# A change to a kernel

A Trainium2 kernel in raw Bass. Each change is traced through the code before it is run; then its result is given, and at the end why.

## The inputs

From the reference program:

~~~python
D_MODEL = 1024
BATCH = 1
SEQ = 256
DEPTH = 2
HEAD_DIM = 64
QBLOCK = 128
ROPE_THETA = 10000.0
PLE_DIM = 256
LN_EPS = 1e-5
RMS_EPS = 1e-6
NEG = -1e30
BIG = 1e30
A_HEADS = 8
IDX_HEADS = 8
IDX_DIM = 64
DSA_TOPK_MAX = 256
B_HEADS = 8
CMP_LEN = 32
CMP_STRIDE = 16
SEL_LEN = 32
SEL_BLOCKS_MAX = 8
WINDOW = 512
C_HEADS = 16
FORGET_BIAS_INIT = 3.0
N_EXPERTS = 64
TOP_K = 8
N_GROUPS = 8
TOPK_GROUPS = 4
D_EXPERT = 256
ROUTED_SCALE = 2.5
EXPERT_BLOCK = 256
N_EVEN = (DEPTH + 1) // 2
N_ODD = DEPTH // 2
ALPHA = (2.0 * DEPTH) ** 0.25
BETA = (8.0 * DEPTH) ** -0.25
MIX_A = A_HEADS * HEAD_DIM
MIX_B = B_HEADS * HEAD_DIM
MIX_EVEN = MIX_A + MIX_B
MIX_ODD = C_HEADS * HEAD_DIM
EVEN_SPLITS = (MIX_A, HEAD_DIM, HEAD_DIM, IDX_HEADS * IDX_DIM, IDX_DIM, IDX_HEADS, MIX_B, 6 * HEAD_DIM, 3 * B_HEADS)
EVEN_COLS = sum(EVEN_SPLITS)
ODD_SPLITS = (MIX_ODD, MIX_ODD, MIX_ODD, C_HEADS)
ODD_COLS = sum(ODD_SPLITS)
kernel_name = 'hybrid_dsa_nsa_fox_moe_trunk'
~~~

The reference program's inputs, by name, type and shape:

~~~text
x: float32 [1, 256, 1024]
p: float32 [2, 1, 256, 256]
ev_w_in: float32 [1, 1024, 2144]
ev_b_gate: float32 [1, 24]
ev_cmp_pos_k: float32 [1, 32, 64]
ev_cmp_w1_k: float32 [1, 2048, 64]
ev_cmp_w2_k: float32 [1, 64, 64]
ev_cmp_pos_v: float32 [1, 32, 64]
ev_cmp_w1_v: float32 [1, 2048, 64]
ev_cmp_w2_v: float32 [1, 64, 64]
ev_w_o: float32 [1, 1024, 1024]
od_w_in: float32 [1, 1024, 3088]
od_b_f: float32 [1, 16]
od_w_o: float32 [1, 1024, 1024]
ln1_g: float32 [2, 1024]
ln1_b: float32 [2, 1024]
ln2_g: float32 [2, 1024]
ln2_b: float32 [2, 1024]
router_w: float32 [2, 1024, 64]
router_bias: float32 [2, 64]
exp_w1: float32 [2, 64, 1024, 256]
exp_w3: float32 [2, 64, 1024, 256]
exp_w2: float32 [2, 64, 256, 1024]
sh_w1: float32 [2, 1024, 256]
sh_w3: float32 [2, 1024, 256]
sh_w2: float32 [2, 256, 1024]
ple_w_gate: float32 [2, 1024, 1024]
ple_w_proj: float32 [2, 256, 1024]
ple_norm_g: float32 [2, 1024]
~~~

## The kernel

This version passes the check below. Parts that the changes do not touch are left out, as marked.

~~~python
from contextlib import ExitStack
import numpy as np
import concourse.bass as bass
from concourse import mybir
ALU = mybir.AluOpType
ACT = mybir.ActivationFunctionType
F32 = mybir.dt.float32
F32R = mybir.dt.float32r
BF16 = mybir.dt.bfloat16
AX_X = mybir.AxisListType.X
P = 128
D = 1024
DC = D // P
# ... lines 14 to 16 left out
HD = 64
# ... lines 18 to 28 left out
CMP_LEN = 32
CMP_STRIDE = 16
N_CMP = (SEQ - CMP_LEN) // CMP_STRIDE + 1
CMP_PAD = 16
NE = 64
# ... lines 34 to 41 left out
ODD_COLS = 3 * D + FOX_HEADS
SLOTS = 64
PAIRS = NE // 2
OCTETS = NE // 8
OSLOT = 8 * SLOTS
TILE_SLOTS = SLOTS // NT
RING = 4
SLOT = 6144
PIECE = 512
UNROLL = 4
# ... lines 52 to 65 left out
def constant_table():
# ... lines 67 to 76 left out
    last = np.arange(N_CMP) * CMP_STRIDE + CMP_LEN - 1
    for c in range(NT):
# ... lines 79 to 81 left out
        ok[:, :N_CMP] = last[None, :] <= (c * P + r)[:, None]
        t[:, C_CBIAS + CMP_PAD * c:C_CBIAS + CMP_PAD * (c + 1)] = np.where(ok, 0.0, NEG)
        t[:, C_CVALID + CMP_PAD * c:C_CVALID + CMP_PAD * (c + 1)] = ok
    t[:N_CMP, C_CCOS:C_CCOS + 32] = cos[last]
    t[:N_CMP, C_CSIN:C_CSIN + 32] = sin[last]
# ... lines 87 to 95 left out
def build_trunk(nc, a, out):
    with ExitStack() as ctx:
# ... lines 98 to 100 left out
        def sem(name):
            if name not in sems:
                sems[name] = ctx.enter_context(nc.semaphore(name))
            return sems[name]
        ps = ctx.enter_context(nc.psum_tensor("ps", [P, 8, 512], F32))
        ring = sb("ring", RING, SLOT)
        const = sb("const", C_END)
        x_tok = sb("x_tok", NT, D)
# ... lines 109 to 114 left out
        y_hi = nc.alloc_sbuf_tensor_at("y_hi", [P, D], F32R, offset=qkT_at)
        y_lo = nc.alloc_sbuf_tensor_at("y_lo", [P, D], F32R, offset=qkT_at + 4 * D)
        x_lo = nc.alloc_sbuf_tensor_at("x_lo", [P, NT, D], F32R, offset=qkT_at + 8 * D)
# ... lines 118 to 124 left out
        x_hi = nc.alloc_sbuf_tensor_at("x_hi", [P, NT, D], F32R, offset=xT_at)
        gates_bf = nc.alloc_sbuf_tensor_at("gates_bf", [P, NT, 3, NE], BF16, offset=proj_at + 4 * DC * OSLOT)
        ident_bf = ctx.enter_context(nc.sbuf_tensor("ident_bf", [P, P], BF16))[:, :]
        causal_bf = ctx.enter_context(nc.sbuf_tensor("causal_bf", [P, P], BF16))[:, :]
        o_tok = sb("o_tok", NT, D)
        gb_row = sb("gb_row", 2, D)
        router_w = sb("router_w", DC, NE)
        router_b = sb("router_b", NE)
# ... lines 133 to 138 left out
        gates = sb("gates", NT, NE)
# ... lines 140 to 154 left out
        v_fox = proj[:, :, :].rearrange("p t n -> p (t n)")[:, 0:NT * D].rearrange("p (t n) -> p t n", t=NT)
# ... lines 156 to 158 left out
        aug_q = proj_flat[:, NT * D:NT * D + 8 * SEQ].rearrange("p (h n) -> p h n", h=8)
# ... lines 160 to 171 left out
        gate_rest = rows[:, 136:136 + NT * NE].rearrange("p (t e) -> p t e", t=NT)
# ... lines 173 to 202 left out
        def static_item(parts, release):
            items.append((parts, release))
        def piece(w, c0, c1):
            n = c1 - c0
            return ((0, DC * n), (DC, n), w.rearrange("(p c) n -> p c n", c=DC)[:, :, c0:c1])
        def piece_by_head(w, c0, c1):
            n = c1 - c0
            return ((0, DC * n), (DC, n), w.rearrange("(c p) n -> p c n", c=DC)[:, :, c0:c1])
        proj_pieces = {
            0: [(512, 1024), (1024, 1536), (1536, 2048), (2048, EVEN_COLS), (0, 512)],
            1: [(3 * D, ODD_COLS)] + [(c, c + PIECE) for c in range(0, 3 * D, PIECE)],
        }
        first_item = {}
        shared_item = {}
        for L in range(DEPTH):
            w_in = a["ev_w_in"][0] if L % 2 == 0 else a["od_w_in"][0]
            w_o = a["ev_w_o"][0] if L % 2 == 0 else a["od_w_o"][0]
            first_item[L] = len(items)
            for n, (c0, c1) in enumerate(proj_pieces[L % 2]):
                static_item([piece(w_in, c0, c1)], ("proj_mm", L, n))
            for n in range(2):
                static_item([piece_by_head(w_o, n * PIECE, (n + 1) * PIECE)], ("wo_mm", L, n))
            shared_item[L] = len(items)
            items.append(("shared", ("shared_down", L, 0)))
            for e in range(NE):
                items.append(("expert", ("exp_down", L, e)))
            static_item([((0, 2 * D), (2, D), a["ple_w_proj"][L].rearrange("(p c) n -> p c n", c=2))], ("ple_mm", L, 0))
            for n in range(2):
                static_item([piece(a["ple_w_gate"][L], n * PIECE, (n + 1) * PIECE)], ("ple_mm", L, 1 + n))
        def release_value(rel):
            what, L, n = rel
            if what == "proj_mm":
                return sem(f"proj_mm{L}"), NT * (n + 1)
            if what == "wo_mm":
                return sem(f"wo_mm{L}"), 2 * (NT - 1) + n + 1
            if what == "shared_down":
                return sem("shared_down"), NT * (L + 1)
            if what == "exp_down":
                return sem("exp_down"), L * PAIRS + n // 2 + 1
            return sem(f"ple_mm{L}"), NT * 2 + n if n else NT
        loaded, down_loaded_at = [], []
        total, down_total = [0] * RING, [0] * RING
        for k, (parts, (_, _, e)) in enumerate(items):
# ... lines 246 to 252 stand in the diff
        down_loaded = [sem(f"down_loaded{s}") for s in range(RING)]
        w1_loaded = [sem(f"w1_loaded{s}") for s in range(RING)]
        def slot_view(k, n, c):
            return ring[:, k % RING, 0:c * n].rearrange("p (c n) -> p c n", c=c)
        def wait_item(eng, k):
            eng.wait_ge(w_loaded[k % RING], loaded[k])
            if items[k][0] == "shared":
                eng.wait_ge(down_loaded[k % RING], down_loaded_at[k])
                eng.wait_ge(w1_loaded[k % RING], down_loaded_at[k])
        UP_N = DC * FE
        DOWN0 = 2 * UP_N
        def ffn_views(slot):
            w1 = ring[:, slot, 0:UP_N].rearrange("p (c f) -> p c f", c=DC)
            w3 = ring[:, slot, UP_N:2 * UP_N].rearrange("p (c f) -> p c f", c=DC)
            w2 = ring[:, slot, DOWN0:DOWN0 + 2 * D].rearrange("p (c n) -> p c n", c=2)
            return w1, w3, w2
        def by_f(h, t):
            return h.rearrange("p (f n) -> p f n", f=2)[:, :, t * P:(t + 1) * P]
        QKT_BATCHES = [((5, 6, 7, 8), 0), ((9,), 2), ((10, 11, 12, 13), 0), ((4,), 2), ((14, 15), 3), ((0, 1, 2, 3), 5)]
        def proj_bank(j, t):
            return 6 + t if j == 4 else 4 + (2 * j + t) % 4
        def rope_views(t, src, n, dst):
            to = o_tok if src == QA else roped
            if src == KS:
                return (proj[:, t, KS:KS + 4 * HD].rearrange("p (n q h k) -> p n q h k", n=2, q=2, h=2)[:, :, 0],
                        roped[:, t, dst * HD:(dst + 4) * HD].rearrange("p (n q h k) -> p n q h k", n=2, q=2, h=2)[:, :, 0],
                        const[:, C_COS + 32 * t:C_COS + 32 * t + 32], const[:, C_SIN + 32 * t:C_SIN + 32 * t + 32])
            return (proj[:, t, src:src + n * HD].rearrange("p (n h k) -> p n h k", n=n, h=2),
                    to[:, t, dst * HD:(dst + n) * HD].rearrange("p (n h k) -> p n h k", n=n, h=2),
                    const[:, C_COS + 32 * t:C_COS + 32 * t + 32], const[:, C_SIN + 32 * t:C_SIN + 32 * t + 32])
        def rope(eng, step, src, dst, cs, sn, tmp, rows_=P):
            n = src.shape[1]
            c = cs.unsqueeze(1).unsqueeze(1)
            s = sn.unsqueeze(1).to_broadcast([rows_, n, 32])
            tmp = tmp[0:rows_, 0:n * 32].rearrange("p (n k) -> p n k", n=n)
            step(eng.tensor_tensor(tmp, src[:, :, 1, :], s, ALU.mult))
            step(eng.tensor_tensor(dst, src, c.to_broadcast([rows_, n, 2, 32]), ALU.mult))
            step(eng.tensor_tensor(dst[:, :, 0, :], dst[:, :, 0, :], tmp, ALU.subtract))
            step(eng.tensor_tensor(tmp, src[:, :, 0, :], s, ALU.mult))
            return eng.tensor_tensor(dst[:, :, 1, :], dst[:, :, 1, :], tmp, ALU.add)
        UNITS = {0: [(what, t, g) for what, t in (("sel", 0), ("win", 0), ("sel", 1), ("dsa", 0), ("win", 1), ("dsa", 1))
                     for g in range(2)],
                 1: [("fox", t, g) for t in range(NT) for g in range(4)]}
        FIRST_UNIT = (0, len(UNITS[0]))
        OUTS = {0: [(7, 0, 3, 4), (6, 0, 7, 0), (7, 1, 9, 4), (6, 1, 11, 0)],
                1: [(6, 0, 1, 0), (7, 0, 3, 4), (6, 1, 5, 0), (7, 1, 7, 4)]}
        CMP_STEP = (6, 12)
        FIRST_SCORES = (1, 2)
        def out_bank(what, g):
            return (6 if g < 2 else 7) if what == "fox" else (6 if what == "dsa" else 7)
        BRANCH = {"sel": (20, 28, VS), "win": (20, 30, VW), "dsa": (0, 8, VA)}
        def n_keys(t):
            return (t + 1) * P
        def unit_slots(g):
            return [4 * g + 2 * j + parity for parity in range(2) for j in range(2)]
        @block.sync
        def _(sp):
            rows_of = "(p c) f -> p (c f)"
            def up_load(slot, w1, w3):
                gate_load(slot, w1)
                lin_load(slot, w3)
            def gate_load(slot, w1):
                sp.dma_start(ring[:, slot, 0:UP_N], w1.rearrange(rows_of, c=DC)).then_inc(w1_loaded[slot], 16)
            def lin_load(slot, w3):
                sp.dma_start(ring[:, slot, UP_N:2 * UP_N], w3.rearrange(rows_of, c=DC)).then_inc(w_loaded[slot], 16)
            def down_load(slot, w2):
                sp.dma_start(ring[:, slot, DOWN0:DOWN0 + 2 * D], w2.rearrange(rows_of, c=2)).then_inc(down_loaded[slot], 16)
            def ffn_load(slot, w1, w3, w2):
                up_load(slot, w1, w3)
                down_load(slot, w2)
            def over_load(L, e):
                up = rows_of
                done = sem(f"over_loaded{L}")
                sp.dma_start(ring[:, 0, 0:UP_N], a["exp_w1"][L, e].rearrange(up, c=DC)).then_inc(done, 16)
                sp.dma_start(ring[:, 0, UP_N:2 * UP_N], a["exp_w3"][L, e].rearrange(up, c=DC)).then_inc(done, 16)
                sp.dma_start(ring[:, 0, DOWN0:DOWN0 + 2 * D], a["exp_w2"][L, e].rearrange(up, c=2)).then_inc(done, 16)
            sp.dma_start(x_tok[:, 0, :], a["x"][0, 0:P, :]).then_inc(sem("x_loaded0"), 16)
            sp.dma_start(ident, a["const"][:, C_ID:C_ID + P]).then_inc(sem("ident_loaded"), 16)
            for L in range(DEPTH):
                k = first_item[L]
                e0 = shared_item[L] + 1
                end = e0 + NE + 3
                while k < end:
# ... lines 336 to 354 stand in the diff
                        with sp.If(flag > 0):
                            sp.wait_ge(sem("exp_down"), (L + 1) * PAIRS)
                            over_load(L, 0)
                            with sp.Fori(1, NE) as e:
                                sp.wait_ge(sem(f"over_added{L}"), e)
                                over_load(L, e)
                            sp.wait_ge(sem(f"over_added{L}"), NE)
                        continue
                    if k >= RING:
                        sp.wait_ge(*release_value(items[k - RING][1]))
                    parts = items[k][0]
                    if parts == "shared":
                        ffn_load(k % RING, a["sh_w1"][L], a["sh_w3"][L], a["sh_w2"][L])
                    elif parts == "expert":
                        e = k - e0
                        ffn_load(k % RING, a["exp_w1"][L, e], a["exp_w3"][L, e], a["exp_w2"][L, e])
                    elif k == 0:
                        (_, (c, n), src), = parts
                        for c0 in (0, 2):
                            sp.dma_start(slot_view(k, n, c)[:, c0:c0 + 2, :], src[:, c0:c0 + 2, :]).then_inc(sem(f"first_rows{c0}"), 16)
                        sp.dma_start(x_tok[:, 1, :], a["x"][0, P:SEQ, :]).then_inc(sem("x_loaded1"), 16)
                        sp.dma_start(slot_view(k, n, c)[:, DC // 2:DC, :], src[:, DC // 2:DC, :]).then_inc(w_loaded[0], 16)
                    else:
                        for (lo, hi), (c, n), src in parts:
                            sp.dma_start(slot_view(k, n, c), src).then_inc(w_loaded[k % RING], 16)
                    if k == 0:
                        sp.dma_start(const[:, P:C_END], a["const"][:, P:C_END]).then_inc(sem("const_loaded"), 16)
                    k += 1
            for t in range(NT):
                for half in range(2):
                    sp.wait_ge(sem(f"ple_out{DEPTH - 1}"), 2 * t + half + 1)
                    cols = slice(half * PIECE, (half + 1) * PIECE)
                    sp.dma_start(out[0, t * P:(t + 1) * P, cols], x_tok[:, t, cols]).then_inc(sem("out_stored"), 16)
            sp.wait_ge(sem("out_stored"), 32 * NT)
        @block.gpsimd
        def _(pool):
            pool.memset(small[:, 0:1024], 0.0).then_inc(sem("small_zero"), 1)
            pool.wait_ge(w_loaded[1], loaded[1])
# ... lines 393 to 418 left out
                pool.dma_start(gb_row[:, 1, :], a[b][L].partition_broadcast(P)).then_inc(sem("gb_loaded"), 16)
            load_layer(0)
            steps = [0]
            def step(ins):
                steps[0] += 1
                ins.then_inc(sem("pool_step"), 1)
                pool.wait_ge(sem("pool_step"), steps[0])
            pool.wait_ge(sem("const_loaded"), 16)
            for n, (src, heads, dst) in enumerate(((KA, 1, 8), (QB, 8, 20), (KS, 2, 28), (QA, 8, 0))):
                if src == QA:
                    pool.wait_ge(sem("cmp_h"), 1)
                for t in range(NT):
                    pool.wait_ge(sem(f"proj_t{t}_0"), (1, 3, 4, 5)[n])
                    ins = rope(pool, step, *rope_views(t, src, heads, dst), rope_tmp[:, :])
                    if t < NT - 1:
                        step(ins)
                ins.then_inc(sem("roped"), 1)
                pool.wait_ge(sem("roped"), n + 1)
            for L in range(DEPTH):
                if L:
                    load_layer(L)
                for v, (what, t, g) in enumerate(UNITS[L % 2]):
                    K = n_keys(t)
                    pool.wait_ge(sem("sc_coef"), FIRST_UNIT[L] + v + 1)
                    part = scores[:, v % 4, 0:4 * K].rearrange("p (s k) -> p s k", s=4)
                    pool.tensor_tensor(part, part, coef[:, v % 4, :].unsqueeze(2).to_broadcast([P, 4, K]), ALU.mult)\
                        .then_inc(sem("sc_scaled"), 1)
                for t in range(NT):
                    pool.wait_ge(sem("ln1_out"), NT * L + t + 1)
                    lo = x_lo[:, t, :].rearrange("p (c n) -> p n c", c=DC)
                    x_t = x_tok[:, t, :].rearrange("p (n c) -> p n c", c=DC)
                    step(pool.tensor_copy(lo, x_t))
                    step(pool.tensor_tensor(lo, x_t, lo, ALU.subtract))
                pool.memset(sel_bf[:, :, :], 0.0).then_inc(sem("sel_bf_zero"), 1)
                pool.wait_ge(sem("shared_up"), NT * (L + 1))
                for t in range(NT):
                    pool.tensor_copy(x_hi[:, t, :].rearrange("p (c n) -> p n c", c=DC),
                                     x_tok[:, t, :].rearrange("p (n c) -> p n c", c=DC)).then_inc(sem("x_split"), 1)
# ... lines 457 to 462 stand in the diff
        def _(pe):
            def transpose_tile(src, t):
                for c in range(DC):
                    ins = pe.transpose(ps[:, 2 * t + c // 4, (c % 4) * P:(c % 4 + 1) * P],
                                       src[:, t, c::DC], ident)
                    if t == 0 and c == DC // 2 - 1:
                        ins.then_inc(sem("xT_tp_half"), 1)
                ins.then_inc(sem("xT_tp"), 1)
            def wait_chunk(j, t, c):
                if c == 0 and t == 0:
                    pe.wait_ge(sem("xT_half"), j + 1)
                elif c == (DC // 2 if t == 0 else 0):
                    wait_tile("xT", j, t)
            def wait_tile(name, j, t):
                pe.wait_ge(sem(name + "_act"), NT * j + t + 1)
                if t > 0:
                    pe.wait_ge(sem(name + "_dve"), (NT - 1) * j + t)
            def unit_scores(L, u):
                what, t, g = UNITS[L % 2][u]
                K = n_keys(t)
                if u >= 2:
                    pe.wait_ge(sem("sc_exp"), FIRST_UNIT[L] + u - 1)
                for j in range(2):
                    heads = [(unit_slots(g)[2 * half + j], slice(HD * half, HD * half + HD),
                              ps[:, 2 * (u % 2) + half, j * K:(j + 1) * K]) for half in range(2)]
                    for h, r, o in heads:
                        q0, k0, _ = BRANCH.get(what, (0, 2 * 8 + 2 * (h // 2), None))
                        ins = pe.matmul(o, qkT[r, (q0 + h) // 2 if what != "fox" else h // 2, t * P:(t + 1) * P],
                                        qkT[r, k0 // 2, 0:K], start=j == 0, stop=False, skip_group_check=True)
                    if what == "fox":
                        for h, r, o in heads:
                            ins = pe.matmul(o, aug_q[r, h // 2, t * P:(t + 1) * P], aug_k[r, 0:K],
                                            start=False, stop=False, skip_group_check=True)
                if u == 0 and L == 0:
                    pe.wait_ge(sem("causal_cast"), 1)
                if what == "dsa":
                    pe.wait_ge(sem("selected"), t + 1)
# ... lines 500 to 592 left out
            def wo(L, t, n, chunks):
                k = shared_item[L] - 2 + n
                if t == 0 and 0 in chunks:
                    wait_item(pe, k)
                w = slot_view(k, PIECE, DC)
# ... lines 598 to 602 left out
            for L in range(DEPTH):
                if L % 2 == 0:
# ... lines 605 to 607 left out
                    def project_first():
                        c0, c1 = proj_pieces[0][0]
                        w = slot_view(0, c1 - c0, DC)
                        def chunks(t, first, last):
                            for c in range(first, last):
# ... lines 613 to 633 left out
                    def index_scores(batch):
                        if batch == 0:
                            pe.wait_ge(sem("qkT_copied"), 2)
                        for n in range(4 * batch, 4 * batch + 4):
                            t, h = n // HEADS, n % HEADS
                            r = slice(HD * (h % 2), HD * (h % 2) + HD)
# ... lines 640 to 651 left out
                    def compressed_hidden(part):
                        if part == 0:
                            pe.wait_ge(sem("cmp_blk"), 1)
                        for l in range(8 * part, 8 * part + 8):
                            for half in range(2):
                                r = slice(HD * half, HD * half + HD)
# ... lines 658 to 723 left out
                else:
# ... lines 725 to 727 left out
                    for t in range(NT):
# ... lines 729 to 737 left out
                        w = slot_view(kq, PIECE, DC)
# ... lines 739 to 748 left out
                    for j in range(1, 4):
                        k = first_item[L] + 1 + j
                        wait_item(pe, k)
                        w = slot_view(k, PIECE, DC)
# ... lines 753 to 766 left out
                    for j in range(2):
                        k = first_item[L] + 5 + j
                        wait_item(pe, k)
                        w = slot_view(k, PIECE, DC)
                        for t in range(NT):
                            last = j == 1 and t == NT - 1
                            if last:
# ... lines 774 to 776 left out
                            for c in range(DC):
                                if last and c % 4 == 0:
# ... lines 779 to 785 left out
                ks = shared_item[L]
# ... lines 787 to 804 left out
                def down_all(slot, tiles=range(NT)):
                    _, _, w2 = ffn_views(slot)
                    for t in tiles:
                        for half in range(2):
                            for f in range(2):
                                ins = pe.matmul(ps[:, 2 * t + half, :], h_all[:, f * SEQ + t * P:f * SEQ + (t + 1) * P],
                                                w2[:, f, half * PIECE:(half + 1) * PIECE], start=(f == 0), stop=(f == 1))
                    return ins
                def router(t, L=L):
# ... lines 814 to 816 left out
                    for c in range(DC):
                        ins = pe.matmul(ps[:, 6 + t, 0:NE], xT[:, c, t * P:(t + 1) * P], router_w[:, c, :],
# ... lines 819 to 824 left out
                wait_item(pe, ks)
                wait_tile("xT", 3 * L + 1, 0)
                up_tile(ks % RING, 0, between).then_inc(sem("shared_up"), 1)
                wait_tile("xT", 3 * L + 1, 1)
                router(1)
                up_tile(ks % RING, 1, None).then_inc(sem("shared_up"), 1)
                pe.wait_ge(sem("shared_h"), NT * L + 1)
                down_all(ks % RING, [0]).then_inc(sem("shared_down"), 1)
                pe.wait_ge(sem("router_dve"), NT * (L + 1))
                for t in range(NT):
                    ins = pe.matmul(ps[:, 6 + t, 0:NE], const[:, C_TRI:C_TRI + P], chosen[:, t, :], start=True, stop=True)
                ins.then_inc(sem("place_mm"), 1)
                pe.wait_ge(sem("shared_h"), NT * L + 2)
                down_all(ks % RING, [1]).then_inc(sem("shared_down"), 1)
                M0 = L * PAIRS
                O0 = L * OCTETS
                def gather(o, j, bank=0, halves=(0, 1)):
                    if j == 0:
                        pe.wait_ge(sem("sel_built"), o + (O0 + 1))
                    for c in halves:
                        by_tile = ps[:, bank + c, :].rearrange("p (e t s) -> p e t s", e=8, t=NT)
                        for t in range(NT):
                            for part in (x_hi, x_lo):
                                ins = pe.matmul(by_tile[:, :, t, :], part[:, t, (2 * j + c) * P:(2 * j + c + 1) * P],
                                                sel[:, t, :].rearrange("p (e s) -> p e s", e=8),
                                                start=(part is x_hi), stop=(part is x_lo), skip_group_check=True)
                    if 1 in halves:
                        ins.then_inc(sem("gathered"), 1)
                def sel_transpose(m, o, u, first=False):
                    if u == 0:
                        pe.wait_ge(sem("sel_bf_built"), o + (O0 + 1))
                    if not first:
                        pe.wait_ge(sem("hT_copied"), m + M0)
                    own = slice(u * P, u * P + P)
                    for t in range(NT):
                        pe.transpose(ps[:, 3, t * HD:(t + 1) * HD].bitcast(BF16), sel_bf[:, t, own], ident_bf)
                    for t in range(NT):
                        cols = slice(2 * m, 2 * m + 2) if isinstance(m, int) else bass.ds(2 * m, 2)
                        ins = pe.matmul(ps[:, 3, SEQ:SEQ + 6], sel_bf[:, t, own], gates_bf[:, t, :, cols],
                                        start=(t == 0), stop=(t == NT - 1))
                    ins.then_inc(sem("selT_tp"), 1)
                def exp_up(m, o, odd, u, par, first):
                    if not first:
                        pe.wait_ge(sem("exp_h"), m + M0)
                    views = [ffn_views((ks + 1 + 2 * par + b) % RING) for b in range(2)]
                    for w in range(2):
                        for b in range(2 if m < 2 else 1):
                            k = ks + 1 + 2 * par + b
                            if w == 0:
                                pe.wait_ge(w1_loaded[k % RING], 16 * (m // 2) + down_loaded_at[k])
                            else:
                                pe.wait_ge(w_loaded[k % RING], 16 * (m // 2) + loaded[k])
                        for c in range(DC):
                            if u == 0 and w == 0 and c % 2 == 0:
                                pe.wait_ge(sem("xe_copied"), 4 * o + (4 * O0 + c // 2 + 1))
                            for b in range(2):
                                ins = pe.matmul(ps[b * SLOTS:(b + 1) * SLOTS, 2, w * FE:(w + 1) * FE],
                                                xe(odd, c)[:, u * P + b * SLOTS:u * P + (b + 1) * SLOTS],
                                                views[b][w][:, c, :],
                                                start=(c == 0), stop=(c == DC - 1))
                        ins.then_inc(sem("exp_gate") if w == 0 else sem("exp_up"), 1)
                def h_transpose(m):
                    pe.wait_ge(sem("exp_h"), m + (M0 + 1))
                    pe.wait_ge(sem("selT_copied"), m + (M0 + 1))
                    for f in range(2):
                        ins = pe.transpose(ps[:, 3, f * P:(f + 1) * P], h_exp[:, f::2], ident)
                    ins.then_inc(sem("hT_tp"), 1)
# ... lines 892 to 903 stand in the diff
                                                hT[:, f, b * SLOTS:(b + 1) * SLOTS],
                                                views[b][:, f, half * PIECE:(half + 1) * PIECE], start=(f == 0), stop=(f == 1))
                        if by_half and half == 0:
                            ins.then_inc(sem("down_half"), 1)
                    ins.then_inc(sem("exp_down"), 1)
                def scatter(m, t, par, first, bank=6):
                    if t == 0:
                        pe.wait_ge(sem("y_split"), m + (M0 + 1))
                    if bank == 0:
                        pe.wait_ge(sem("y_added"), 2 * m + 2 * M0)
                    elif not (first and t == 0):
                        pe.wait_ge(sem("y_added"), 2 * m + (2 * M0 + t))
                    for half in range(2):
                        for part in (y_hi, y_lo):
                            ins = pe.matmul(ps[:, bank + half, :], selT[:, par, t * P:(t + 1) * P],
                                            part[:, half * PIECE:(half + 1) * PIECE],
                                            start=(part is y_hi), stop=(part is y_lo))
                    ins.then_inc(sem("scattered"), 1)
                def pe_step(m, o, odd, u, gather_next=True, selT_next=True, scatter_last=True, first=False):
                    par = u % 2
                    exp_up(m, o, odd, u, par, first and M0 == 0)
                    if scatter_last:
                        scatter(m - 1, 0, 1 - par, M0 == 0 and isinstance(m, int) and m == 1)
                    if gather_next:
                        pe.wait_ge(sem("xe_copied"), 4 * o + (4 * O0 + 4 + u))
                        gather(o + 1, u, halves=(0, 1) if scatter_last else (0,))
                    h_transpose(m)
                    if gather_next and not scatter_last:
                        gather(o + 1, u, halves=(1,))
                    if scatter_last:
                        scatter(m - 1, 1, 1 - par, False, bank=6 if gather_next else 0)
                    if selT_next:
                        sel_transpose(m + 1, o + 1 if u == 3 else o, (u + 1) % 4)
                    exp_down(m, par, first and M0 == 0, by_half=not selT_next)
                pe.wait_ge(sem("x_split"), NT * (L + 1))
                gather(0, 0, bank=4)
                pe.wait_ge(sem("shared_added"), NT * L + 1)
                gather(0, 1, bank=0)
# ... lines 942 to 960 left out
                for u in range(4):
                    if u == 1:
                        pe.wait_ge(sem("pT_done"), L + 1)
                    pe_step(PAIRS - 4 + u, OCTETS - 1, False, u, gather_next=False, selT_next=u < 3)
                pe.wait_ge(sem("over_flag"), L + 1)
                flag = pe.value_load(over_int[0:1, 0:1], min_val=0, max_val=1)
                pe.wait_ge(sem("y_added"), 2 * (M0 + PAIRS - 1))
                for half in range(2):
                    if half == 0:
                        pe.wait_ge(sem("y_split_half"), L + 1)
                    else:
                        pe.wait_ge(sem("y_split"), M0 + PAIRS)
                    for t, bank in ((0, 6), (1, 2)):
                        for part in (y_hi, y_lo):
                            ins = pe.matmul(ps[:, bank + half, :], selT[:, 1, t * P:(t + 1) * P],
                                            part[:, half * PIECE:(half + 1) * PIECE],
                                            start=(part is y_hi), stop=(part is y_lo))
                        ins.then_inc(sem("scattered_half") if half == 0 else sem("scattered"), 1)
                with pe.If(flag > 0):
                    pe.wait_ge(sem("y_added"), 2 * (M0 + PAIRS))
# ... lines 981 to 986 left out
                    with pe.Fori(0, NE) as e:
# ... lines 988 to 991 left out
                    pe.wait_ge(sem(f"over_added{L}"), NE)
                kp = ks + 1 + NE
                pe.wait_ge(sem("pT_done"), L + 1)
                wait_item(pe, kp)
                w = slot_view(kp, D, 2)
                for t in range(NT):
                    if t == 1:
                        pe.wait_ge(sem("y_added"), 2 * (M0 + PAIRS) - 1)
                    for half in range(2):
                        for c in range(2):
                            ins = pe.matmul(ps[:, 4 + 2 * t + half, :], ple_pT[:, c, t * P:(t + 1) * P],
                                            w[:, c, half * PIECE:(half + 1) * PIECE], start=(c == 0), stop=(c == 1))
# ... lines 1004 to 1006 left out
                for t in range(NT):
                    for n in range(2):
# ... lines 1009 to 1013 left out
                        w = slot_view(kp + 1 + n, PIECE, DC)
# ... lines 1015 to 1021 left out
        def _(act):
# ... lines 1023 to 1032 left out
            def attention(L):
                units = UNITS[L % 2]
                U, B = len(units), FIRST_UNIT[L]
                for u in range(U + 4):
# ... lines 1037 to 1058 left out
                    for n, (bank, t, last, c0) in enumerate(OUTS[L]):
                        if n % 2 == 0 and u == last + 4:
                            act.wait_ge(sem("pv_mm"), B + last + 1)
# ... lines 1062 to 1076 left out
            for L in range(DEPTH):
# ... lines 1078 to 1080 left out
                if L % 2 == 0:
# ... lines 1082 to 1097 left out
                    def duplicate(name, need, src):
                        act.wait_ge(sem(name), need)
                        if src == 28:
                            two = roped[:, :, src * HD:(src + 4) * HD].rearrange("p t (n q d) -> p t n q d", n=2, q=2)
                            act.activation(two[:, :, :, 1], two[:, :, :, 0], ACT.Copy).then_inc(sem("dup"), 1)
# ... lines 1103 to 1128 left out
                else:
# ... lines 1130 to 1139 left out
                    for j in range(2):
                        act.wait_ge(sem(f"proj_mm{L}"), NT + 8 + 2 * j + 1)
                        act.activation(v_fox[:, 0, j * PIECE:(j + 1) * PIECE], ps[:, 4 + 2 * j, :], ACT.Copy)\
# ... lines 1143 to 1151 left out
                for t in range(NT):
                    act.wait_ge(sem("router_mm"), NT * L + t + 1)
                    act.activation(sig[:, t, :], ps[:, 6 + t, 0:NE], ACT.Exp, scale=-1.0).then_inc(sem("router_e"), 1)
# ... lines 1155 to 1162 left out
                M0 = L * PAIRS
                def later(m, n):
                    return M0 > 0 or not isinstance(m, int) or m >= n
                O0 = L * OCTETS
                def xe_copy(o, odd, j, bank=0):
                    act.wait_ge(sem("gathered"), 4 * o + (4 * O0 + j + 1))
                    if j == 0 and later(o, 2):
                        act.wait_ge(sem("exp_up"), 4 * o + (M0 - 4))
                    act.activation(xe_two(odd, 2 * j), ps[:, bank:bank + 2, :], ACT.Copy).then_inc(sem("xe_copied"), 1)
                def silu(m):
                    act.wait_ge(sem("exp_up"), m + (M0 + 1))
# ... lines 1174 to 1176 left out
                def hT_copy(m):
                    act.wait_ge(sem("hT_tp"), m + (M0 + 1))
                    if later(m, 1):
                        act.wait_ge(sem("exp_down"), m + M0)
                    act.activation(hT, ps[:, 3, 0:2 * P].rearrange("p (f n) -> p f n", f=2), ACT.Copy).then_inc(sem("hT_copied"), 1)
                def selT_copy(m, par):
# ... lines 1183 to 1187 left out
                    act.activation(selT[:, par, :], ps[:, 3, 0:SEQ // 2].bitcast(BF16), ACT.Copy)
                    for b in range(2):
                        rows_b = slice(b * SLOTS, (b + 1) * SLOTS)
                        ins = act.activation(gate_parts[rows_b], ps[rows_b, 3, SEQ + b:SEQ + 6:2], ACT.Copy,
                                             accum_out=slot_gate[rows_b, par:par + 1])
                    ins.then_inc(sem("selT_copied"), 1)
                def y_high(m):
                    act.wait_ge(sem("exp_down"), m + (M0 + 1))
# ... lines 1196 to 1198 left out
                def y_high_by_half(m):
                    act.wait_ge(sem("scattered"), 2 * m + 2 * M0)
                    act.wait_ge(sem("down_half"), L + 1)
                    act.activation(y_hi[:, 0:PIECE], ps[:, 4, :], ACT.Copy).then_inc(sem("y_high_half"), 1)
                    act.wait_ge(sem("exp_down"), m + (M0 + 1))
                    act.activation(y_hi[:, PIECE:D], ps[:, 5, :], ACT.Copy).then_inc(sem("y_high"), 1)
# ... lines 1205 to 1220 left out
                with act.Fori(0, OCTETS // 2 - 1) as i:
# ... lines 1222 to 1226 left out
                for u in range(3):
                    act_step(PAIRS - 4 + u, OCTETS - 1, False, u, gather_next=False)
                act.wait_ge(sem("over_flag"), L + 1)
                flag = act.value_load(over_int[0:1, 0:1], min_val=0, max_val=1)
                act_step(PAIRS - 1, OCTETS - 1, False, 3, gather_next=False, selT_next=False)
                with act.If(flag > 0):
# ... lines 1233 to 1237 left out
                    with act.Fori(0, NE) as e:
# ... lines 1239 to 1243 left out
                for t in range(NT):
                    act.wait_ge(sem(f"ple_mm{L}"), t + 1)
                    act.activation(roped[:, t, 0:D], ps[:, 4 + 2 * t:6 + 2 * t, :], ACT.Square,
# ... lines 1247 to 1251 left out
                for t in range(NT):
                    for half in range(2):
                        act.wait_ge(sem(f"ple_mm{L}"), NT + 2 * t + half + 1)
                        act.wait_ge(sem("ple_sq"), NT * (L + 1))
                        act.activation(roped[:, t, half * PIECE:(half + 1) * PIECE], ps[:, 2 * t + half, :], ACT.Sigmoid)\
                           .then_inc(sem("ple_sig"), 1)
        @block.vector
        def _(dve):
# ... lines 1260 to 1306 left out
            def attention(L):
                units = UNITS[L % 2]
                U, B = len(units), FIRST_UNIT[L]
                for u in range(U + 4):
# ... lines 1311 to 1340 left out
                    for n, (bank, t, last, c0) in enumerate(OUTS[L]):
                        if n % 2 == 1 and u == last + 4:
                            dve.wait_ge(sem("pv_mm"), B + last + 1)
# ... lines 1344 to 1353 left out
            def layer_norm(L, which, other):
                j = 3 * L + which - 1
                summed = x_tok if which == 1 else y_acc
                for t in range(NT):
                    for half in range(2):
                        xs = summed[:, t, half * PIECE:(half + 1) * PIECE]
# ... lines 1360 to 1374 left out
            for L in range(DEPTH):
# ... lines 1376 to 1380 left out
                if L % 2 == 0:
# ... lines 1382 to 1388 left out
                    def compressed_blocks():
# ... lines 1390 to 1393 left out
                        for half in range(2):
                            rows_l = slice(half * CMP_STRIDE, (half + 1) * CMP_STRIDE)
# ... lines 1396 to 1460 left out
                else:
# ... lines 1462 to 1485 left out
                    for j in range(2):
# ... lines 1487 to 1489 left out
                        dve.tensor_copy(v_fox[:, 1, j * PIECE:(j + 1) * PIECE], ps[:, 4 + 2 * j + 1, :])\
# ... lines 1491 to 1530 left out
                for t in range(NT):
                    ins = dve.tensor_tensor(place[:, t, :], ps[:, 6 + t, 0:NE], chosen[:, t, :], ALU.mult)
# ... lines 1533 to 1536 left out
                M0 = L * PAIRS
                def later(m, n):
                    return M0 > 0 or not isinstance(m, int) or m >= n
                O0 = L * OCTETS
                def one_hot(dst, o):
                    cols = slice(8 * o, 8 * o + 8) if isinstance(o, int) else bass.ds(8 * o, 8)
                    for t in range(NT):
                        own = (dst[:, t, :].rearrange("p (e s) -> p e s", e=8) if dst is sel else
                               dst[:, t, :].rearrange("p (e t s) -> p e t s", e=8, t=NT)[:, :, t, :])
                        ins = dve.tensor_tensor(own, place[:, t, cols].unsqueeze(2).to_broadcast([P, 8, TILE_SLOTS]),
# ... lines 1547 to 1564 left out
                def gate_h(m, par):
# ... lines 1566 to 1569 left out
                    dve.scalar_tensor_tensor(h_exp, h_silu, slot_gate[:, par:par + 1], ps[:, 2, FE:2 * FE], ALU.mult, ALU.mult)\
# ... lines 1571 to 1584 left out
                def y_low_by_half(m):
                    dve.wait_ge(sem("y_high_half"), L + 1)
                    dve.tensor_tensor(y_lo[:, 0:PIECE], ps[:, 4, :], y_hi[:, 0:PIECE], ALU.subtract).then_inc(sem("y_split_half"), 1)
                    dve.wait_ge(sem("y_high"), m + (M0 + 1))
                    dve.tensor_tensor(y_lo[:, PIECE:D], ps[:, 5, :], y_hi[:, PIECE:D], ALU.subtract).then_inc(sem("y_split"), 1)
                def add_last(t, half, bank):
                    ys = y_acc[:, t, half * PIECE:(half + 1) * PIECE]
# ... lines 1592 to 1594 left out
                    else:
                        dve.wait_ge(sem("scattered"), 2 * (M0 + PAIRS - 1) + t + 1)
                        dve.tensor_tensor(ys, ps[:, bank + half, :], ys, ALU.add).then_inc(sem("y_added"), 1)
                        dve.wait_ge(sem("y_added"), 2 * (M0 + PAIRS - 1) + t + 1)
                def stats_of(t, half):
                    seq(dve.bn_stats(stats[:, t, half, :], y_acc[:, t, half * PIECE:(half + 1) * PIECE]))
                def dve_step(m, o, u, build=True, build_bf=True, add=True, second=6):
# ... lines 1602 to 1608 left out
                    if isinstance(m, int) and m == PAIRS - 1:
# ... lines 1610 to 1612 left out
                    if isinstance(m, int) and PAIRS - 3 <= m < PAIRS - 1:
                        add_residual(m - (PAIRS - 3), m)
# ... lines 1615 to 1627 left out
                with dve.Fori(1, OCTETS - 2) as o:
                    for u in range(4):
                        dve_step(4 * o + u, o, u)
                for u in range(4):
                    dve_step(PAIRS - 8 + u, OCTETS - 2, u, build=False)
                for u in range(3):
                    dve_step(PAIRS - 4 + u, OCTETS - 1, u, build=False, build_bf=False, second=0)
                dve.wait_ge(sem("over_flag"), L + 1)
                flag = dve.value_load(over_int[0:1, 0:1], min_val=0, max_val=1)
                dve_step(PAIRS - 1, OCTETS - 1, 3, build=False, build_bf=False, second=0)
# ... lines 1638 to 1643 left out
                with dve.If(flag > 0):
                    with dve.Fori(0, NE) as e:
# ... lines 1646 to 1648 left out
                        for t in range(NT):
                            ins = dve.scalar_tensor_tensor(y_acc[:, t, :], ps[:, 2 * t:2 * t + 2, :].rearrange("p b n -> p (b n)"),
                                                           gates_over[:, t, bass.ds(e, 1)], y_acc[:, t, :], ALU.mult, ALU.add)
                        ins.then_inc(sem(f"over_added{L}"), 1)
                    dve.wait_ge(sem(f"over_added{L}"), NE)
                    for half in range(2):
                        dve.bn_stats(stats[:, 0, half, :], y_acc[:, 0, half * PIECE:(half + 1) * PIECE])                           .then_inc(sem(f"over_added{L}"), 1)
                    dve.wait_ge(sem(f"over_added{L}"), NE + 2)
# ... lines 1657 to 1659 left out
                for t in range(NT):
                    dve.wait_ge(sem("ple_sq"), NT * L + t + 1)
                    rsqrt(ple_ss[:, t:t + 1], 1.0 / D, RMS_EPS)
# ... lines 1663 to 1666 left out
                for t in range(NT):
                    for half in range(2):
                        cols = slice(half * PIECE, (half + 1) * PIECE)
                        dve.wait_ge(sem("ple_sig"), 2 * NT * L + 2 * t + half + 1)
                        seq(dve.tensor_tensor(y_acc[:, t, cols], y_acc[:, t, cols], roped[:, t, cols], ALU.mult))
                        dve.tensor_tensor(x_tok[:, t, cols], x_tok[:, t, cols], y_acc[:, t, cols], ALU.add)\
                           .then_inc(sem(f"ple_out{L}"), 1)
_INS = ['x', 'p', 'ev_w_in', 'ev_b_gate', 'ev_cmp_pos_k', 'ev_cmp_w1_k', 'ev_cmp_w2_k', 'ev_cmp_pos_v',
        'ev_cmp_w1_v', 'ev_cmp_w2_v', 'ev_w_o', 'od_w_in', 'od_b_f', 'od_w_o', 'ln1_g', 'ln1_b', 'ln2_g', 'ln2_b',
        'router_w', 'router_bias', 'exp_w1', 'exp_w3', 'exp_w2', 'sh_w1', 'sh_w3', 'sh_w2', 'ple_w_gate',
        'ple_w_proj', 'ple_norm_g']
def kernel(**inputs):
# ... lines 1679 to 1688 left out
    out = nc.dram_tensor("out_0_dram", (1, SEQ, D), _mybir.dt.float32, kind="ExternalOutput").ap()
# ... lines 1690 to 1692 left out
~~~

## The check

Each version is built for the chip and then run in the instruction-level simulator with its race detector on. The run must end, and the outputs must be finite and agree with the reference within bounds. A version can fail by a data race, a semaphore race, a deadlock, NaN or inf, wrong values, a read of memory that it has not written, or a refusal by the build. The simulator fills memory that was never written with NaN and refuses most reads of bytes that still belong to an earlier tile.

## Change 1, to the kernel above

~~~diff
--- before.py
+++ after.py
@@ -246,7 +246,7 @@
             ffn = parts in ("shared", "expert")
             signals = not (parts == "expert" and e >= UNROLL and e % 2)
             total[k % RING] += 16 * ((1 if ffn else len(parts)) if signals else 0)
-            down_total[k % RING] += 16 if ffn and signals else 0
+            down_total[k % RING] += 0 if not ffn or not signals else 64 if parts == "expert" and e == NE - 2 else 16
             loaded.append(total[k % RING])
             down_loaded_at.append(down_total[k % RING])
         w_loaded = [sem(f"w_loaded{s}") for s in range(RING)]
@@ -336,19 +336,32 @@
                     if k == e0 + UNROLL:
                         def two_slots(s, c0, c1):
                             return ring[:, s:s + 2, c0:c1] if s + 1 < RING else ring[:, s::1 - RING, c0:c1]
-                        with sp.Fori(1, NE // UNROLL) as i:
-                            for u in range(0, UNROLL, 2):
-                                s = (e0 + u) % RING
-                                two = bass.ds(i * UNROLL + u, 2)
-                                sp.wait_ge(sem("exp_gate"), i * 2 + (L * PAIRS + u // 2 - 1))
-                                sp.dma_start(two_slots(s, 0, UP_N), a["exp_w1"][L, two].rearrange("e (p c) f -> p e (c f)", c=DC))\
-                                  .then_inc(w1_loaded[s], 16)
-                                sp.wait_ge(sem("exp_up"), i * 2 + (L * PAIRS + u // 2 - 1))
-                                sp.dma_start(two_slots(s, UP_N, 2 * UP_N), a["exp_w3"][L, two].rearrange("e (p c) f -> p e (c f)", c=DC))\
-                                  .then_inc(w_loaded[s], 16)
-                                sp.wait_ge(sem("exp_down"), i * 2 + (L * PAIRS + u // 2 - 1))
+                        def pair_load(i, u, halves=False):
+                            s = (e0 + u) % RING
+                            e = i * UNROLL + u
+                            two = slice(e, e + 2) if isinstance(i, int) else bass.ds(e, 2)
+                            sp.wait_ge(sem("exp_gate"), i * 2 + (L * PAIRS + u // 2 - 1))
+                            sp.dma_start(two_slots(s, 0, UP_N), a["exp_w1"][L, two].rearrange("e (p c) f -> p e (c f)", c=DC))\
+                              .then_inc(w1_loaded[s], 16)
+                            sp.wait_ge(sem("exp_up"), i * 2 + (L * PAIRS + u // 2 - 1))
+                            sp.dma_start(two_slots(s, UP_N, 2 * UP_N), a["exp_w3"][L, two].rearrange("e (p c) f -> p e (c f)", c=DC))\
+                              .then_inc(w_loaded[s], 16)
+                            sp.wait_ge(sem("exp_down"), i * 2 + (L * PAIRS + u // 2 - 1))
+                            if not halves:
                                 sp.dma_start(two_slots(s, DOWN0, DOWN0 + 2 * D), a["exp_w2"][L, two].rearrange("e (p c) f -> p e (c f)", c=2))\
                                   .then_inc(down_loaded[s], 16)
+                                return
+                            for half in range(2):
+                                cols = slice(half * PIECE, (half + 1) * PIECE)
+                                for b in range(2):
+                                    w2 = ring[:, (s + b) % RING, DOWN0:DOWN0 + 2 * D].rearrange("p (c f) -> p c f", c=2)
+                                    sp.dma_start(w2[:, :, cols], a["exp_w2"][L, e + b].rearrange("(p c) f -> p c f", c=2)[:, :, cols])\
+                                      .then_inc(down_loaded[s], 16)
+                        with sp.Fori(1, NE // UNROLL - 1) as i:
+                            for u in range(0, UNROLL, 2):
+                                pair_load(i, u)
+                        pair_load(NE // UNROLL - 1, 0)
+                        pair_load(NE // UNROLL - 1, 2, halves=True)
                         k = e0 + NE
                         sp.wait_ge(sem("over_flag"), L + 1)
                         flag = sp.value_load(over_int[0:1, 0:1], min_val=0, max_val=1)
@@ -457,6 +470,8 @@
                 pool.wait_ge(sem("place_max"), L + 1)
                 pool.partition_all_reduce(over_all, over_row, P, bass.bass_isa.ReduceOp.max).then_inc(sem("place_all"), 1)
                 pool.wait_ge(sem("exp_up"), L * PAIRS + PAIRS - 4)
+                last = shared_item[L] + 1 + NE - 2
+                pool.wait_ge(down_loaded[last % RING], down_loaded_at[last])
                 load_rows(L, 1)
                 load_rows(L, 2)
         @block.tensor
@@ -892,12 +907,15 @@
                 def exp_down(m, par, first, by_half=False):
                     for b in range(2 if m < 2 else 1):
                         k = ks + 1 + 2 * par + b
-                        pe.wait_ge(down_loaded[k % RING], 16 * (m // 2) + down_loaded_at[k])
+                        pe.wait_ge(down_loaded[k % RING], 16 * (m // 2) + (16 if by_half else 0) + down_loaded_at[k])
                     pe.wait_ge(sem("hT_copied"), m + (M0 + 1))
                     if not first:
                         pe.wait_ge(sem("y_split"), m + M0)
                     views = [ffn_views((ks + 1 + 2 * par + b) % RING)[2] for b in range(2)]
                     for half in range(2):
+                        if half and by_half:
+                            k = ks + 1 + 2 * par
+                            pe.wait_ge(down_loaded[k % RING], 16 * (m // 2) + 48 + down_loaded_at[k])
                         for f in range(2):
                             for b in range(2):
                                 ins = pe.matmul(ps[b * SLOTS:(b + 1) * SLOTS, 4 + half, :],
~~~

### Trace

1. Hunks in order.
 - Totals: `down_total` for slot `k % RING` grows by 64 at expert `NE - 2` = 62, otherwise by 16 or 0 as before.
 - SP loop: the body becomes `pair_load`. `Fori` runs 1..14, then two static calls handle i = 15. The last call splits the w2 load into four DMAs, all on `down_loaded[s]`.
 - Pool: a wait on `down_loaded[last % RING]` at `down_loaded_at[last]` goes in before `load_rows`.
 - PE: `exp_down` with `by_half` waits 16 higher at its start, and waits again at +48 before half 1.

2. Layer 0 slots and totals. The items are 5 projection pieces and 2 wo pieces, so ks = 7 and e0 = 8. Expert 2 is k = 10, slot 2, and nothing earlier incremented `down_loaded[2]`, so `down_loaded_at[10]` = 16. Experts 6, 10, ..., 58 bring the total to 15·16 = 240. Expert 62 is k = 70, slot 70 % 4 = 2, and its total is 240 + 64 = 304. Expert 63 is odd and past `UNROLL`, so it adds nothing. In the code, DMAs for expert 63's data signal `down_loaded[s]` with s = (8 + 2) % 4 = 2. The four increments of 16 match the 64.

3. Layer 1. Layer 0 has 7 + 1 + 64 + 3 = 75 items. Layer 1 adds 7 + 2, giving ks = 84 and e0 = 85. Expert 2 is k = 87, slot 3. Earlier increments of `down_loaded[3]` are the layer 0 shared item (k = 7) and layer 0 expert 3 (k = 11), 32 in all, so `down_loaded_at[87]` = 48. Expert 62 is k = 147, slot 3, and its total is 32 + 15·16 + 64 = 336. PE's full wait is 240 + 48 + 48 = 336, so the counts agree here too.

4. Loop bounds on SP. The old `Fori(1, 16)` covered i = 1..15. The new one covers 1..14 and the static calls give i = 15 with u = 0 (experts 60, 61) and u = 2 (experts 62, 63). For u = 2 the waits are 15·2 + 32L + 1 - 1 = 30 + 32L on `exp_gate`, `exp_up` and `exp_down`. The previous user of that slot pair is pair 29, whose completion makes `exp_down` 30 + 32L. The overwrite is therefore ordered behind its reader.

5. Addresses and shapes. With s = 3 in layer 1, `(s + b) % RING` gives 3 and 0. PE's views use `(ks + 1 + 2 * par + b) % RING` with par = 1: 87 % 4 = 3 and 88 % 4 = 0. The destination `w2[:, :, cols]` is [128, 2, 512] and the source, `"(p c) f -> p c f"` with c = 2, is the same. The row mapping is that of `"e (p c) f -> p e (c f)"`. Runs are 512 floats, contiguous, and the partition comes from dim 0. All four pieces together cover both slots' 2·D columns, so no stale bytes remain.

6. Which step takes `by_half`? `exp_down(m, par, first and M0 == 0, by_half=not selT_next)` has `selT_next=u < 3` in the final loop, so among the printed calls only m = 31, u = 3 splits. There m is an int, par = 1, and `range(2 if m < 2 else 1)` runs once. Calls in the omitted lines 942 to 960 are not visible.

7. Pool's wait: could it close a cycle? It needs all four w2 pieces of pair 31. Those need `exp_down` ≥ 30 + 32L. What pool issues afterwards is `load_rows(L, 1)` and `load_rows(L, 2)`, the rows for the second norm and the PLE step. The printed PE steps through pair 29 wait on `xe_copied`, `exp_h`, `y_split`, `y_added` and the like, none of them raised by pool. Pool's value is the final total of that slot in the layer, 304 or 336. The next increment of the same semaphore in layer 0 is in layer 1, much later, and the value is a full count. No deadlock appears.

8. PE's first-half wait, layer 0. It is `16 * (m // 2) + (16 if by_half else 0) + down_loaded_at[k]` = 240 + 16 + 16 = 272. Before the four DMAs the semaphore stands at 240, settled: pair 29 was multiplied only after PE saw it, and SP waited for `exp_down` 30. So 272 means 32 of the 64 new counts. Which 32?

9. SP issues, with no wait in between: half 0 of expert 62, half 0 of expert 63, half 1 of expert 62, half 1 of expert 63, each `.then_inc(down_loaded[s], 16)`. PE wants the first two. The issue order is right, but does it fix the completion order? The Trainium skill's DMA page says completion is not FIFO per issuing engine, that each DMA's increment is made of separate engine counts, and that two DMAs in flight sharing one semaphore let a later one's early completions fill an earlier one's wait. Each transfer has 128 partitions, so it spreads over 16 engines. If one engine lags on DMA 2 and another is already through DMA 3, the count reaches 32 above base with part of DMA 2 not landed.

10. Does another line order them? `hT_copied` at m + 1 and `y_split` at m come from ACT and DVE and carry nothing about these DMAs. Pool's new wait requires all four, but PE does not wait on pool between it and this step in the printed lines: `x_split` and `sel_bf_zero` are earlier, and `gb_loaded` is not a PE wait printed here. The w1 and w3 waits concern `w1_loaded` and `w_loaded`, other DMAs. Nothing closes the question, so the 272 wait (304 in layer 1) can be met by different increments.

11. Consequence in memory: the half 0 matmuls then read `views[b][:, f, 0:PIECE]`, written by DMAs 1 and 2, with only that ambiguous wait between. The same place could be described as a data race. The defect lies in the semaphore itself, since the value 272 is reachable through DMA 3 or 4. The printed code elsewhere keeps partial arrivals on separate semaphores: `first_rows0`, `first_rows2` and `w_loaded[0]` for item 0, and `w1_loaded`, `w_loaded` and `down_loaded` for an expert.

12. PE's second-half wait: 240 + 48 + 16 = 304 is the complete sum of all four, so it is unambiguous. Later, the layer 1 load into slot 2 follows that wait through the release chain, so the count is settled.

13. Ring reuse after the experts: items 72 to 75 wait for `exp_down` of the item four before, for instance k = 74 waits on expert 62's release, value L·32 + 62 // 2 + 1 = 32. That is behind both halves. The overflow path waits for `(L + 1) * PAIRS` as before.

14. Weighing: counts, slots, shapes and progress all hold. The one fault is the half-way wait on a semaphore shared by four unordered DMAs, first met in layer 0 at pair 31. It exists on every run as a missing order, though numbers might come out right if the DMAs happen to finish in order. The forecast is that the race detector reports the wait on `down_loaded[2]` as one that different increments can meet. A data race report on the ring bytes is the second possibility.

Verdict before the run: it fails with a semaphore race (chance of passing: 13 in 100).

### Result

The version failed with a semaphore race.

~~~text
SemaphoreRace: PE (I-3661) waits for semaphore $106 down_loaded2 >= 272, which can be met by SP (I-142) (incremented it to 256), SP (I-143) (incremented it to 272) and also by SP (I-144) (incremented it to 288), SP (I-145) (incremented it to 304): on hardware the wait may pass after either.
~~~

## Trying a fix

Steps 8 and 9 found it: `I-3661` waits for `down_loaded2` >= 272, and `I-142` and `I-143` (half 0) or `I-144` and `I-145` (half 1) can supply the 32 above 240. Half 1 needs its own semaphore, awaited by PE and pool.

~~~diff
--- before.py
+++ after.py
@@ -247,5 +247,5 @@
             signals = not (parts == "expert" and e >= UNROLL and e % 2)
             total[k % RING] += 16 * ((1 if ffn else len(parts)) if signals else 0)
-            down_total[k % RING] += 0 if not ffn or not signals else 64 if parts == "expert" and e == NE - 2 else 16
+            down_total[k % RING] += 0 if not ffn or not signals else 32 if parts == "expert" and e == NE - 2 else 16
             loaded.append(total[k % RING])
             down_loaded_at.append(down_total[k % RING])
@@ -357,5 +357,5 @@
                                     w2 = ring[:, (s + b) % RING, DOWN0:DOWN0 + 2 * D].rearrange("p (c f) -> p c f", c=2)
                                     sp.dma_start(w2[:, :, cols], a["exp_w2"][L, e + b].rearrange("(p c) f -> p c f", c=2)[:, :, cols])\
-                                      .then_inc(down_loaded[s], 16)
+                                      .then_inc(sem("down_rest") if half else down_loaded[s], 16)
                         with sp.Fori(1, NE // UNROLL - 1) as i:
                             for u in range(0, UNROLL, 2):
@@ -473,4 +473,5 @@
                 last = shared_item[L] + 1 + NE - 2
                 pool.wait_ge(down_loaded[last % RING], down_loaded_at[last])
+                pool.wait_ge(sem("down_rest"), 32 * (L + 1))
                 load_rows(L, 1)
                 load_rows(L, 2)
@@ -915,6 +916,5 @@
                     for half in range(2):
                         if half and by_half:
-                            k = ks + 1 + 2 * par
-                            pe.wait_ge(down_loaded[k % RING], 16 * (m // 2) + 48 + down_loaded_at[k])
+                            pe.wait_ge(sem("down_rest"), 32 * (L + 1))
                         for f in range(2):
                             for b in range(2):
~~~

The first wait becomes the full `down_loaded` sum: 240 + 32 = 272 in layer 0, 272 + 32 = 304 in layer 1. `down_rest` reaches exactly 32 and 64. Layer 1 increments follow PE's layer 0 waits, so pool's waits are safe too. The risks are one more semaphore and a fault in left-out lines, such as a consumer of pool's later rows. Both look small, and a pass is likely. Chance of passing: 88 in 100.

The patched version deadlocked.

~~~text
DeadlockException: Deadlock detected!
simulate(): machine quiescent with 5 timeline(s) still parked — deadlock:
  The program has branches, so an instruction said to be still to come may never run.
  Core 0: PE is stuck at I-4502 (EventSemaphore, just before kernel.py:897): w1_loaded2 (Sem110) is 272 and must be >= 288. Everything found on this core that adds to it has run; SP I-213 (DMACopy, kernel.py:315) is the last in program order.
  Core 0: DVE is stuck at I-9500 (EventSemaphore, just before kernel.py:1588): exp_silu (Sem240) is 32 and must be >= 33. ACT I-7798 (Activation, kernel.py:1194) would add 1, but comes 1 instruction after I-7797, where ACT is stuck; 15 more instructions would add to it.
[cut]
~~~

### A second try, on top of the first

The semaphore race is gone; a fault it hid now shows. PE's `I-4502` wants `w1_loaded2` >= 288 and sees 272; the message is cut after DVE. `exp_up` and `wait_item` take their `w1_loaded` targets from `down_loaded_at`. In layer 0, `w1_loaded2` gains 16 for each of experts 2, 6, ..., 62, in all 256, and layer 1's expert 1 (k = 86) makes 272. `down_total`, however, grew by 32 at expert 62, so `down_loaded_at[86]` is 288. The change's `down_total` line set this off: its 64 would demand even more. Both counts must stay in step. Restoring 16 there also serves left-out users: `down_loaded[s]` keeps one piece, expert 63's half 0 moves to its own semaphore, and half 1 stays on `down_rest`.

~~~diff
--- before.py
+++ after.py
@@ -247,5 +247,5 @@
             signals = not (parts == "expert" and e >= UNROLL and e % 2)
             total[k % RING] += 16 * ((1 if ffn else len(parts)) if signals else 0)
-            down_total[k % RING] += 0 if not ffn or not signals else 32 if parts == "expert" and e == NE - 2 else 16
+            down_total[k % RING] += 16 if ffn and signals else 0
             loaded.append(total[k % RING])
             down_loaded_at.append(down_total[k % RING])
@@ -357,5 +357,5 @@
                                     w2 = ring[:, (s + b) % RING, DOWN0:DOWN0 + 2 * D].rearrange("p (c f) -> p c f", c=2)
                                     sp.dma_start(w2[:, :, cols], a["exp_w2"][L, e + b].rearrange("(p c) f -> p c f", c=2)[:, :, cols])\
-                                      .then_inc(sem("down_rest") if half else down_loaded[s], 16)
+                                      .then_inc(sem("down_rest") if half else sem("down_pair") if b else down_loaded[s], 16)
                         with sp.Fori(1, NE // UNROLL - 1) as i:
                             for u in range(0, UNROLL, 2):
@@ -473,4 +473,5 @@
                 last = shared_item[L] + 1 + NE - 2
                 pool.wait_ge(down_loaded[last % RING], down_loaded_at[last])
+                pool.wait_ge(sem("down_pair"), 16 * (L + 1))
                 pool.wait_ge(sem("down_rest"), 32 * (L + 1))
                 load_rows(L, 1)
@@ -909,5 +910,7 @@
                     for b in range(2 if m < 2 else 1):
                         k = ks + 1 + 2 * par + b
-                        pe.wait_ge(down_loaded[k % RING], 16 * (m // 2) + (16 if by_half else 0) + down_loaded_at[k])
+                        pe.wait_ge(down_loaded[k % RING], 16 * (m // 2) + down_loaded_at[k])
+                    if by_half:
+                        pe.wait_ge(sem("down_pair"), 16 * (L + 1))
                     pe.wait_ge(sem("hT_copied"), m + (M0 + 1))
                     if not first:
~~~

At `I-4502` the target becomes 256 + 16 = 272, the value reached. PE's pair 31 wait on `down_loaded` is 256 in layer 0 and 288 in layer 1, with `down_pair` at 16 and 32 and `down_rest` at 32 and 64. Every wait is then a full sum of what was issued. The remaining risks are layer 1 faults hidden by the deadlock and the one further semaphore; both look small. Chance of passing: 91 in 100.

The patched version passed the check.

The run confirms that both faults are gone in the check; the patched version was not run on a chip. The patch cures them and keeps the split by halves. It costs two semaphores, `down_pair` and `down_rest`, and pool waits for all four pieces. "Both counts must stay in step" is too strong: a separate table for `w1_loaded` would do. That 16 serves left-out users is a guess, and no run tested pool's two added waits alone.

## Why change 1 failed

The rule is in the message and in the Trainium skill's DMA page: completion is not FIFO per issuing engine, and two DMAs in flight on one semaphore can fill each other's count. A wait for part of the increments is safe when each increment that it does not count is ordered after the wait, or after the increments that it does count. Half 1's DMAs were ordered after neither. Before the change, one DMA brought both experts' w2, and its 16 was the whole count.

The second fault has a rule too: a target taken from a table is right only while that table's counts match the increments of the semaphore waited for. `w1_loaded` shared `down_loaded_at`, which was right while both grew by 16 together.

A chip would be harmed too: the half 0 matmuls could read w2 columns that have not landed.

The trace in hindsight. The forecast was right about the race. Steps 8 and 9 decided it.

Step 14 is false: "Counts, slots, shapes and progress all hold. The one fault". With change 1 as written, `down_total[2]` is 304 after layer 0, so in layer 1 `exp_up` at k = 86 waits for 304 + 16 = 320 on `w1_loaded[2]`. That semaphore stops at 272, since layer 1's pair loads signal slots 1 and 3. Steps 2 and 3 compared the new total with the increments of `down_loaded` alone. The first try kept the slip with a growth of 32 instead of 64, and its run hung at that wait, at 288. The patched version lacks this fault, because the table grows by 16 again.

Step 6 left the calls in lines 942 to 960 open. The run that passed settles them: they come before the last loop, so a call there with `by_half` would wait for `down_pair`, whose DMA SP issues only after `exp_down` reaches 30 + 32L, and it would hang.

To carry over. When one DMA is split into parts that a consumer waits for separately, check for each partial wait that every increment it leaves out is on another semaphore, or is ordered after the wait or after the increments that it counts. When an entry of a count table changes, check every other semaphore whose waits read the same table, in the next layer too.
